# A change to a kernel

A Trainium2 kernel in Tile. Each change is traced through the code before it is run; then its result is given, and at the end why.

## The inputs

From the reference program:

~~~python
D_MODEL = 1024
BATCH = 1
SEQ = 1024
DEPTH = 1
POOL_WINDOWS = (2, 4, 8, 16)
POOL_WIDTH = D_MODEL // 2
POOL_GROUP = POOL_WIDTH // len(POOL_WINDOWS)
N_HEADS = 8
QK_NOPE = 64
QK_ROPE = 32
QK_HEAD = QK_NOPE + QK_ROPE
V_HEAD = 64
ATTN_WIDTH = N_HEADS * V_HEAD
Q_LORA = D_MODEL // 4
KV_LORA = D_MODEL // 8
MIX_WIDTH = POOL_WIDTH + ATTN_WIDTH
IN_SPLITS = (POOL_WIDTH, POOL_WIDTH, Q_LORA, KV_LORA, QK_ROPE, ATTN_WIDTH)
IN_WIDTH = sum(IN_SPLITS)
ROPE_THETA = 10000.0
Q_BLOCK = 128
EPS = 1e-6
kernel_name = "hybrid_pool_mla_adaln_encoder_layer"
_drawn_inputs = setup_inputs
def setup_inputs(seed: int = 0) -> dict:
    key = jax.random.key(seed)
    ks = jax.random.split(key, 20)
    L, D = DEPTH, D_MODEL
    nrm = lambda k, shape, fan: jax.random.normal(k, shape, jnp.float32) * fan ** -0.5
    gain = lambda k, shape: 1.0 + 0.05 * jax.random.normal(k, shape, jnp.float32)
    return {
        "x": jax.random.normal(ks[0], (BATCH, SEQ, D), jnp.float32),
        "c": jax.random.normal(ks[1], (BATCH, D), jnp.float32),
        "positions": jnp.tile(jnp.arange(SEQ, dtype=jnp.int32)[None, :], (BATCH, 1)),
        "ada_w": nrm(ks[2], (L, D, 3 * D), D) * 0.5,
        "ada_b": 0.02 * jax.random.normal(ks[3], (L, 3 * D), jnp.float32),
        "norm_g": gain(ks[4], (L, D)),
        "w_in": nrm(ks[5], (L, D, IN_WIDTH), D),
        "pool_w": nrm(ks[6], (L, len(POOL_WINDOWS), POOL_GROUP, POOL_GROUP), POOL_GROUP),
        "pool_scale": gain(ks[7], (L, POOL_WIDTH)),
        "g_q_lat": gain(ks[8], (L, Q_LORA)),
        "w_uq": nrm(ks[9], (L, Q_LORA, N_HEADS * QK_HEAD), Q_LORA),
        "g_kv_lat": gain(ks[10], (L, KV_LORA)),
        "w_ukv": nrm(ks[11], (L, KV_LORA, N_HEADS * (QK_NOPE + V_HEAD)), KV_LORA),
        "g_qnorm": gain(ks[12], (L, QK_HEAD)),
        "g_knorm": gain(ks[13], (L, QK_HEAD)),
        "w_out": nrm(ks[14], (L, MIX_WIDTH, D), MIX_WIDTH),
    }
def setup_inputs(seed=0):
    import zlib
    import numpy as np
    out = dict(_drawn_inputs(seed))
    spreads = {}
    factors = {'ada_b': 5.407,
     'norm_g': 5.913,
     'pool_scale': 8.0,
     'g_q_lat': 8.0,
     'w_uq': 4.902,
     'g_kv_lat': 8.0,
     'g_qnorm': 8.0,
     'g_knorm': 8.0}
    for name, (base, spread) in spreads.items():
        noise = np.random.default_rng([zlib.crc32(name.encode()), seed]).standard_normal(out[name].shape)
        drawn = base * np.exp(spread * noise) if base else spread * noise
        out[name] = __import__('jax').numpy.asarray(drawn.astype(out[name].dtype))
    for name, factor in factors.items():
        out[name] = (out[name] * factor).astype(out[name].dtype)
    return out
~~~

## The kernel

This version passes the check below. Parts that the changes do not touch are left out, as marked.

~~~python
from contextlib import ExitStack
import concourse.bass as bass
import concourse.tile as tile
from concourse import mybir
from concourse._compat import with_exitstack
from concourse.masks import make_identity
F32 = mybir.dt.float32
F32R = mybir.dt.float32r
F16 = mybir.dt.float16
I32 = mybir.dt.int32
AF = mybir.ActivationFunctionType
ALU = mybir.AluOpType
AX = mybir.AxisListType
PSUM = bass.MemoryType.PSUM
P = 128
S = 1024
D = 1024
NK = 8
H = 8
LAT = 416
HD = 96
HW = 97
VW = 130
EPS = 1e-6
WINDOWS = (2, 4, 8, 16)
MAGIC = 12582912.0
TWO_PI_PARTS = (6.28125, 0.001934051513671875, 1.255422830581665e-06, 2.430839973754928e-10)
INV_2PI = 0.15915494309189535
GC = 384
XH = 6
XS = (0, 1)
YX = (1, 2)
SMK = 0
SQ = 512
TBK = 4
YS = (8, 9, 10, 11, 12, 13)
NF = 6
LAG = 6
RR = (1,)
RS = 4
ONE = ()
GTG = ("xl5", "xh6", "xl6", "xh7")
RT = ("xh4", "xl4", "xh5", "xh1")
LN2 = 0.6931471805599453
SM_AB, SM_NG, SM_GL, SM_PS, SM_INV, SM_EDGE, SM_N = 0, 24, 32, 35, 39, 55, 119
@with_exitstack
def body(ctx, tc, small, cond, xT, ada_sc, ada_sh, ada_gt, w_lat, w_fm, pool_w, w_uq, w_ukv, gains, pos, w_out, out):
    nc = tc.nc
    V, A, G, T, SY = nc.vector, nc.scalar, nc.gpsimd, nc.tensor, nc.sync
    def f32(ap):
        return ap.bitcast(F32)
    cp = ctx.enter_context(tc.tile_pool(name="const", bufs=1))
    wp = ctx.enter_context(tc.tile_pool(name="wring", bufs=2))
    xp = ctx.enter_context(tc.tile_pool(name="xsplit", bufs=1))
    def const(shape, name, dt=F32):
        return cp.tile(shape, dt, tag=name, name=name)
# ... lines 57 to 69 left out
    ebias = const([P, 1], "ebias")
    V.memset(ebias, 6.0 * LN2)
    ab1 = const([P, NK], "ab1")
    a_col = const([P, NK], "a_col")
# ... lines 74 to 80 left out
    esc = const([P, 1], "esc")
    nesc = const([P, 1], "nesc")
    xh = [xp.tile([P, S], F32R, tag=f"xh{k}", name=f"xh{k}") for k in range(NK)]
    xl = [xp.tile([P, S], F32R, tag=f"xl{k}", name=f"xl{k}") for k in range(NK)]
    def mod_col(dst, w, cb):
        V.scalar_tensor_tensor(w, w, 1.0, cb, ALU.mult, ALU.mult, accum_out=dst)
    def rsqrt0(y, v):
        V.tensor_scalar(y.bitcast(I32), v.bitcast(I32), 1, None, ALU.logical_shift_right)
        V.tensor_scalar(y.bitcast(I32), y.bitcast(I32), -1.0, 1597463007.0, ALU.mult, ALU.add)
    def rsqrt_(tmp, dst, ssq, n, d):
        v, t = tmp[:, 0, :n], tmp[:, 1, :n]
        V.tensor_scalar(v, ssq, 1.0 / d, EPS, ALU.mult, ALU.add)
        rsqrt0(dst, v)
        for _ in range(3):
            V.tensor_tensor(t, dst, dst, ALU.mult)
            V.scalar_tensor_tensor(t, t, -0.5, v, ALU.mult, ALU.mult)
            V.scalar_tensor_tensor(dst, t, 1.5, dst, ALU.add, ALU.mult)
    pre = ctx.enter_context(ExitStack())
    bank = pre.enter_context(tc.tile_pool(name="psB", bufs=7, space=PSUM))
    smallp = pre.enter_context(tc.tile_pool(name="psC", bufs=1, space=PSUM))
    def bk(name):
        return bank.tile([P, 512], F32, tag="b", name=name)
    def sbk(name):
        return smallp.tile([P, 512], F32, tag="sm", name=name)
    fm_ps = {}
    def fm_weights(i):
        raw = wp.tile([P, NK, P], F32, tag="raw", name=f"fraw{i}")
        SY.dma_start(raw, w_fm[i])
        hi = wp.tile([P, NK, P], F32R, tag="whi", name=f"whi{i}")
        lo = wp.tile([P, NK, P], F32R, tag="wlo", name=f"wlo{i}")
        for k in range(NK):
            ak = a_col[:, k:k + 1]
            A.activation(hi[:, k, :], raw[:, k, :], AF.Copy, scale=ak)
            V.scalar_tensor_tensor(lo[:, k, :], raw[:, k, :], ak, f32(hi[:, k, :]), ALU.mult, ALU.subtract)
        return raw, hi, lo
    def fm_bias(i, pb):
        G.tensor_tensor(pb, pb, shift.unsqueeze(2).broadcast_to([P, NK, P]), ALU.mult)
        for n in (4, 2, 1):
            G.tensor_tensor(pb[:, :n], pb[:, :n], pb[:, n:2 * n], ALU.add)
        psb = sbk(f"psb{i}")
        T.matmul(psb[:, 0:1], pb[:, 0, :], ones[:, 0:1], start=True, stop=True)
        V.tensor_copy(bias_fm[:, i:i + 1], psb[:, 0:1])
    def fm_mm(i, hi, lo, k0=0, k1=NK):
        if k0 == 0:
            fm_ps[i] = [bk(f"fps{i}_{n}") for n in range(2)]
        ps = fm_ps[i]
        for k in range(k0, k1):
            for j, (w, x_) in enumerate(((hi, xh), (hi, xl), (lo, xh))):
                for n in range(2):
                    T.matmul(ps[n], w[:, k, :], x_[k][:, n * 512:(n + 1) * 512],
                             start=(k == 0 and j == 0), stop=(k == NK - 1 and j == 2))
        return ps
    fm_w = {}
    def fm_tile(i):
        if i not in fm_w:
            fm_w[i] = fm_weights(i)
        raw, hi, lo = fm_w.pop(i)
        if i + 1 < 12:
            fm_w[i + 1] = fm_weights(i + 1)
        ps = fm_mm(i, hi, lo)
        fm_bias(i, raw)
        return ps
    tab = ctx.enter_context(ExitStack())
    tb = tab.enter_context(tc.tile_pool(name="tab", bufs=1, side="right"))
    TA = tb.tile([P, NK, 32], F32, tag="TA", name="TA")
    TB = tb.tile([P, NK, 32], F32, tag="TB", name="TB")
    krr = tb.tile([P, NK, 32], F32, tag="krr", name="krr")
    rqk = tb.tile([P, 2, NK, H], F32, tag="rqk", name="rqk")
    up = ctx.enter_context(ExitStack())
    mp = up.enter_context(tc.tile_pool(name="mid", bufs=1, side="right"))
    lat = mp.tile([P, NK, LAT], F32, tag="lat", name="lat")
    rlat = mp.tile([P, 2, NK], F32, tag="rlat", name="rlat")
    gn = rb[:, 704:896].rearrange("p (i c) -> p i c", i=2)
    ggk = mp.tile([P, 64], F32, tag="ggk", name="ggk")
    gqr, gkr = gn[:, 0, 64:], gn[:, 1, 64:]
    KA = krr
    KB = mp.tile([P, NK, 32], F32, tag="KB", name="KB")
    pos_i = mp.tile([P, NK], I32, tag="pos_i", name="pos_i")
    posf = mp.tile([P, NK], F32, tag="posf", name="posf")
    wu_tags = ("wuqh", "wuql", "wkvh", "wkvl")
    with ExitStack() as pa:
        ap = pa.enter_context(tc.tile_pool(name="pA", bufs=1))
        cb = ap.tile([P, D], F32, tag="cb", name="cb")
        SY.dma_start(sm, small)
        SY.dma_start(cb, cond)
        A.activation(cb, cb, AF.Silu)
        wlh = [ap.tile([P, LAT], F32R, tag=f"wlh{k}", name=f"wlh{k}") for k in range(NK)]
        wll = [ap.tile([P, LAT], F32R, tag=f"wll{k}", name=f"wll{k}") for k in range(NK)]
        wlr = [ap.tile([P, LAT], F32, tag=f"wlr{k}", name=f"wlr{k}") for k in range(NK)]
        sumsq = ap.tile([P, S], F32, tag="sumsq", name="sumsq")
        a_raw = ap.tile([P, NK], F32, tag="a_raw", name="a_raw")
        sh_raw = ap.tile([P, NK], F32, tag="sh_raw", name="sh_raw")
        NT1 = 7
        lps = [bk(f"lps{t}") for t in range(NT1)]
        def lat_mm(ps, t, k, passes=(0, 1, 2)):
            ts_ = slice(t * P, (t + 1) * P)
            for i in passes:
                l, r = ((xh, wlh), (xh, wll), (xl, wlh))[i]
                T.matmul(ps[:, :LAT], l[k][:, ts_], r[k], start=(k == 0 and i == 0),
                         stop=(k == NK - 1 and i == 2))
        ascs = []
        for k in range(NK):
            pool, tag = (wp, "raw") if k in (0, 1, 6, 7) else (mp, wu_tags[k - 2])
            ascs.append(pool.tile([P, D], F32, tag=tag, name=f"asc{k}"))
        def lat_prep(k):
            xr = ap.tile([P, S], F32, tag="xr", name=f"xr{k}", bufs=3)
            asc = ascs[k]
            SY.dma_start(asc, ada_sc[k])
            if k == 0:
                V.tensor_scalar(ab1, adab_s[:, 8:16], 1.0, None, ALU.add)
            SY.dma_start(xr, xT[k])
            SY.dma_start(wlr[k], w_lat[k])
            mod_col(a_raw[:, k:k + 1], asc, cb)
            V.tensor_scalar(a_col[:, k:k + 1], a_raw[:, k:k + 1], ab1[:, k:k + 1], ng_s[:, k:k + 1],
                            ALU.add, ALU.mult)
            A.activation(xh[k], xr, AF.Copy)
            G.tensor_tensor(xl[k], xr, f32(xh[k]), ALU.subtract)
            A.activation(wlh[k], wlr[k], AF.Copy, scale=a_col[:, k:k + 1])
            V.scalar_tensor_tensor(wll[k], wlr[k], a_col[:, k:k + 1], f32(wlh[k]), ALU.mult, ALU.subtract)
            return xr
        def lat_sq(k, xr):
            if k == 0:
                A.activation(sumsq, xr, AF.Square)
            else:
                sq = ap.tile([P, S], F32, tag="sq", name=f"sq{k}", bufs=2)
                A.activation(sq, xr, AF.Square)
                for eng, c_ in ((V, slice(0, SQ)), (G, slice(SQ, S))):
                    eng.tensor_tensor(sumsq[:, c_], sumsq[:, c_], sq[:, c_], ALU.add)
        def small_loads():
            SY.dma_start(gn, gains)
            SY.dma_start(pos_i, pos)
        def tables():
            V.tensor_tensor(ggk, gn[:, 0, 0:64], gn[:, 1, 0:64], ALU.mult)
            gm = rb[:, 512:704].rearrange("p (i c) -> p i c", i=3)
            p2 = ap.tile([P, 4], F32, tag="p2", name="p2")
            for i, g_ in enumerate((ggk, gqr, gkr)):
                n = g_.shape[1]
                V.scalar_tensor_tensor(gm[:, i, :n], g_, -1.0, g_, ALU.mult, ALU.max)
                V.tensor_reduce(p2[:, i:i + 1], gm[:, i, :n], AX.X, ALU.max)
            V.tensor_scalar(p2[:, 0:3], p2[:, 0:3], 1e-15, 1e15, ALU.max, ALU.min)
            V.tensor_scalar(p2[:, 0:3].bitcast(I32), p2[:, 0:3].bitcast(I32), 0x7F800000, None, ALU.bitwise_and)
# ... lines 222 to 268 left out
        rsqrt_(ap.tile([P, 2, NK], F32, tag="rx", name="rx"), rstd, pst[:, :NK], NK, D)
# ... lines 270 to 273 left out
        for d in range(NK):
            if d < 4:
                ash = mp.tile([P, D], F32, tag=wu_tags[d], name=f"ash{d}")
            elif d < 7:
                ash = ap.tile([P, D], F32, tag="xr", name=f"ash{d}", bufs=3)
            else:
                ash = ap.tile([P, D], F32, tag="sq", name=f"ash{d}", bufs=2)
# ... lines 281 to 285 left out
        for t in range(NK):
            dg = ap.tile([P, P], F32, tag="dg", name=f"dg{t}", bufs=3)
# ... lines 288 to 295 left out
        lacc = ap.tile([P, LAT], F32, tag="lacc", name="lacc")
# ... lines 297 to 306 left out
        for t in range(NK):
            V.scalar_tensor_tensor(lat[:, t, :], lat[:, t, :], rstd[:, t:t + 1], lbias, ALU.mult, ALU.add)
            for j, (c0, c1) in enumerate(((0, 256), (256, 384))):
                jk = ap.tile([P, 256], F32, tag="ljk", name=f"ljk{t}{j}", bufs=2)
                A.activation(jk[:, :c1 - c0], lat[:, t, c0:c1], AF.Square, accum_out=lssq[:, j, t:t + 1])
        wuqh = mp.tile([P, 2, 768], F32R, tag="wuqh", name="wuqh")
        wuql = mp.tile([P, 2, 768], F32R, tag="wuql", name="wuql")
        wkvh = mp.tile([P, 1024], F32R, tag="wkvh", name="wkvh")
        wkvl = mp.tile([P, 1024], F32R, tag="wkvl", name="wkvl")
        for k in range(2):
            uqr = ap.tile([P, 768], F32, tag="xr", name=f"uqr{k}", bufs=3)
# ... lines 318 to 321 left out
        ukr = ap.tile([P, 1024], F32, tag="xr", name="ukr", bufs=3)
# ... lines 323 to 325 left out
        rsqrt_(cp.tile([P, 2, NK], F32, tag="rq", name="rq"), rlat[:, 0, :], lssq[:, 0, :], NK, 256)
        rsqrt_(cp.tile([P, 2, NK], F32, tag="rk", name="rk"), rlat[:, 1, :], lssq[:, 1, :], NK, 128)
        sqv = ap.tile([P, 512], F32, tag="sq", name="sqv", bufs=2)
# ... lines 329 to 339 left out
    qp = ctx.enter_context(tc.tile_pool(name="qkv", bufs=1, reuse_waits="tile"))
    QT = qp.tile([P, NK, H, HD], F32, tag="QT", name="QT")
    KT = qp.tile([P, NK, H, HD], F32, tag="KT", name="KT")
    VT = qp.tile([P, NK, H, VW], F16, tag="VT", name="VT")
    G.memset(VT[:, :, :, 64:65], 1.0)
    yp = [qp.tile([P, S], F32, tag="yp0", name="yp0")]
    upl = up.enter_context(tc.tile_pool(name="pU", bufs=1, side="right"))
    ssq = upl.tile([P, 2, NK, H], F32, tag="ssq", name="ssq")
    kr2 = upl.tile([P, NK], F32, tag="kr2", name="kr2")
    rkv = upl.tile([P, NK], F32, tag="rkv", name="rkv")
    V.tensor_scalar(rkv, rlat[:, 1, :], vsc, None, ALU.mult)
    def rope_key():
        V.tensor_tensor(KA, lat[:, :, 384:416], KA, ALU.mult)
        V.tensor_tensor(KB, lat[:, :, 384:416], KB, ALU.mult)
        V.tensor_tensor(krr[:, :, 0:16], KA[:, :, 0:16], KB[:, :, 16:32], ALU.subtract)
        V.tensor_tensor(krr[:, :, 16:32], KA[:, :, 16:32], KB[:, :, 0:16], ALU.add)
    def rb_mul(dst, ps):
        for n in range(2):
            V.tensor_tensor(dst[:, n * 512:(n + 1) * 512], ps[n], rb[:, n * 512:(n + 1) * 512], ALU.mult)
    def up_tr(t):
        pt = sbk(f"pt{t}")
        for j in range(3):
            T.transpose(pt[:, j * P:(j + 1) * P], lat[:, t, j * P:(j + 1) * P], ident)
        lth = upl.tile([P, 3, P], F32R, tag="lth", name=f"lth{t}", bufs=2)
        ltl = upl.tile([P, 3, P], F32R, tag="ltl", name=f"ltl{t}", bufs=2)
        p3 = pt[:, :384].rearrange("p (j c) -> p j c", j=3)
        A.activation(lth, p3, AF.Copy)
        V.tensor_tensor(ltl, p3, f32(lth), ALU.subtract)
        return lth, ltl
    def up_tok(t, lth, ltl):
        rq = rlat[:, 0, t:t + 1]
        rk = rlat[:, 1, t:t + 1]
        for n in range(2):
# ... lines 373 to 380 left out
            A.activation(pqv, pqv, AF.Square, scale=rq)
            V.tensor_reduce(ssq[:, 0, t, n * 4:n * 4 + 4], pqv, AX.X, ALU.add)
        pkv = []
        for n in range(2):
            pk = bk(f"pk{t}{n}")
            for i, (l, r) in enumerate(((lth, wkvh), (lth, wkvl), (ltl, wkvh))):
                T.matmul(pk, l[:, 2, :], r[:, n * 512:(n + 1) * 512], start=(i == 0), stop=(i == 2))
            pkv.append(pk.rearrange("p (h d) -> p h d", h=H))
        V.scalar_tensor_tensor(KT[:, t, :, 0:64], pkv[0], rk, ggk.unsqueeze(1).broadcast_to([P, H, 64]),
                               ALU.mult, ALU.mult)
        A.activation(pkv[0], pkv[0], AF.Square, scale=rk)
        V.tensor_reduce(ssq[:, 1, t, :], pkv[0], AX.X, ALU.add)
        A.activation(VT[:, t, :, 0:64], pkv[1], AF.Copy, scale=rkv[:, t:t + 1])
        V.scalar_tensor_tensor(VT[:, t, :, 65:129], pkv[1], rkv[:, t:t + 1], VT[:, t, :, 0:64],
                               ALU.mult, ALU.subtract)
        jk = upl.tile([P, 32], F32, tag="jk", name=f"jk{t}", bufs=2)
        A.activation(jk, lat[:, t, 384:416], AF.Square, accum_out=kr2[:, t:t + 1])
    def up_norm():
        V.tensor_tensor(ssq[:, 1], ssq[:, 1], kr2.unsqueeze(2).broadcast_to([P, NK, H]), ALU.add)
        tmp = upl.tile([P, 2, P], F32, tag="lth", name="rh", bufs=2)
        rsqrt_(tmp, rqk.rearrange("p a t h -> p (a t h)"), ssq.rearrange("p a t h -> p (a t h)"), 2 * NK * H, 96)
        V.tensor_scalar(rqk[:, 0], rqk[:, 0], 128.0 * HD ** -0.5, None, ALU.mult)
        V.tensor_scalar(rqk[:, 1], rqk[:, 1], ksc, None, ALU.mult)
# ... lines 404 to 409 left out
    for t in range(NK):
        if t == 2:
            fm_w[2] = fm_weights(2)
        nxt = up_tr(t + 1) if t + 1 < NK else None
        up_tok(t, *lt)
        lt = nxt
# ... lines 416 to 419 left out
    gp = ctx.enter_context(tc.tile_pool(name="gates", bufs=1, reuse_waits="tile"))
    yp += [gp.tile([P, S], F32, tag=f"yp{i}", name=f"yp{i}") for i in range(1, 4)]
    dpx = ctx.enter_context(ExitStack())
    dp = dpx.enter_context(tc.tile_pool(name="pD", bufs=1, side="right", reuse_waits="tile"))
    def pool_sums(gi, ps):
        w = WINDOWS[gi]
        u = dp.tile([P, S + 16], F32, tag="t0", name=f"u{gi}")
        G.memset(u[:, 0:8], 0.0)
        G.memset(u[:, S + 8:], 0.0)
        uc = u[:, 8:S + 8]
        rb_mul(uc, ps)
        A.activation(uc, uc, AF.Identity, bias=bias_fm[:, 2 * gi + 1:2 * gi + 2])
        s_ = gp.tile([P, S + 16], F32, tag="gT0", name=f"s{gi}_0")
        G.tensor_tensor(s_[:, 1:S + 15], u[:, 0:S + 14], u[:, 1:S + 15], ALU.add)
        lo_, m = 1, 1
        for lev in range(gi):
            n_ = gp.tile([P, S + 16], F32, tag=f"gT{1 - lev % 2}", name=f"s{gi}_{lev + 1}")
            l2, h2 = lo_ + m, S + 16 - lo_ - m
            G.tensor_tensor(n_[:, l2:h2], s_[:, l2 - m:h2 - m], s_[:, l2 + m:h2 + m], ALU.add)
            s_, lo_, m = n_, l2, m * 2
        hw = w // 2
        V.tensor_tensor(s_[:, 8:8 + hw], s_[:, 8:8 + hw], edge_s[:, gi * 16:gi * 16 + hw], ALU.mult)
        V.tensor_tensor(s_[:, S + 8 - hw:S + 8], s_[:, S + 8 - hw:S + 8],
                        edge_s[:, gi * 16 + 8:gi * 16 + 8 + hw], ALU.mult)
        sc = s_[:, 8:S + 8]
        V.scalar_tensor_tensor(sc, sc, 1.0 / w, uc, ALU.mult, ALU.subtract)
        dh = gp.tile([P, S], F32R, tag="gT2", name=f"dh{gi}")
        dl = gp.tile([P, S], F32R, tag="gT3", name=f"dl{gi}")
        A.activation(dh, sc, AF.Copy)
        V.tensor_tensor(dl, sc, f32(dh), ALU.subtract)
        return dh, dl
    def pool_map(gi, dh, dl):
        pwr = dp.tile([P, P], F32, tag="pwr", name=f"pwr{gi}")
        SY.dma_start(pwr, pool_w[gi])
        pwh = dp.tile([P, P], F32R, tag="pwh", name=f"pwh{gi}")
        pwl = dp.tile([P, P], F32R, tag="pwl", name=f"pwl{gi}")
# ... lines 456 to 464 left out
    def up_tail(t):
        V.tensor_tensor(QT[:, t], QT[:, t], rqk[:, 0, t, :].unsqueeze(2).broadcast_to([P, H, HD]), ALU.mult)
        V.tensor_tensor(KT[:, t, :, 0:64], KT[:, t, :, 0:64],
                        rqk[:, 1, t, :].unsqueeze(2).broadcast_to([P, H, 64]), ALU.mult)
        V.tensor_tensor(KT[:, t, :, 64:], krr[:, t, :].unsqueeze(1).broadcast_to([P, H, 32]),
                        rqk[:, 1, t, :].unsqueeze(2).broadcast_to([P, H, 32]), ALU.mult)
        ra = dp.tile([P, H, 32], F32, tag="ra", name=f"ra{t}")
        rbt = dp.tile([P, H, 32], F32, tag="rbt", name=f"rbt{t}")
        V.tensor_tensor(ra, QT[:, t, :, 64:], TA[:, t, :].unsqueeze(1).broadcast_to([P, H, 32]), ALU.mult)
        V.tensor_tensor(rbt, QT[:, t, :, 64:], TB[:, t, :].unsqueeze(1).broadcast_to([P, H, 32]), ALU.mult)
        V.tensor_tensor(QT[:, t, :, 64:80], ra[:, :, 0:16], rbt[:, :, 16:32], ALU.subtract)
        V.tensor_tensor(QT[:, t, :, 80:96], ra[:, :, 16:32], rbt[:, :, 0:16], ALU.add)
    pend = None
    for gi in range(4):
        if gi == 0:
            up_tail(0)
        else:
            rb_mul(yp[gi], fm_tile(2 * gi))
            A.activation(yp[gi], yp[gi], AF.Silu, bias=bias_fm[:, 2 * gi:2 * gi + 1])
        ps = fm_tile(2 * gi + 1) if gi else fm_ps[1]
        if pend is not None:
            pool_map(*pend)
        pend = (gi, *pool_sums(gi, ps))
        if gi:
            up_tail(2 * gi - 1)
# ... lines 490 to 492 left out
    def gate_tile(i, ps):
        gT[i] = gp.tile([P, S], F32, tag=f"gT{i}", name=f"gT{i}")
        rb_mul(gT[i], ps)
        A.activation(gT[i], gT[i], AF.Silu, bias=bias_fm[:, 8 + i:9 + i])
    gate_tile(0, fm_tile(8))
    ps = fm_tile(9)
    pool_map(*pend)
    gate_tile(1, ps)
    dpx.close()
    tab.close()
    dpx = ctx.enter_context(ExitStack())
    dp = dpx.enter_context(tc.tile_pool(name="pD2", bufs=1, side="right", reuse_waits="tile"))
    ep = ctx.enter_context(tc.tile_pool(name="pE", bufs=2, reuse_waits="tile"))
    qs, ks, mx = {}, {}, {}
    rs = [bk, bk]
    srcs = {}
    def src_init(b, tiles):
        srcs[b] = tiles
        for w in range(2):
            V.memset(tiles[w][:, :, :, 0:1], 0.0)
            V.memset(tiles[w][:, :, :, HW:], 0.0)
        V.memset(tiles[1][:, 0, :, 0:1], 1.0)
    def conv_hi(h, w, t0=0, t1=NK):
        V.tensor_copy(srcs[h % 2][w][:, 0, t0:t1, 1:HW], (QT, KT)[w][:, t0:t1, h, :])
    def conv_lo(h, w, eng, t0=0, t1=NK):
        s_ = srcs[h % 2][w]
        eng.tensor_tensor(s_[:, 1, t0:t1, 1:HW], (QT, KT)[w][:, t0:t1, h, :], s_[:, 0, t0:t1, 1:HW], ALU.subtract)
    def turn(h, w):
        if h == 0:
            d_ = (dp.tile([P, 2, S], F16, tag="t2", name="q0") if w == 0 else
                  dp.tile([P, 2, S], F16, tag="t3", name="k0"))
        else:
            d_ = xp.tile([P, 2, S], F16, tag=f"x{'hl'[w]}{h % 3}", name=f"{'qk'[w]}{h}")
        SY.dma_start_transpose(d_.rearrange("p a (t c) -> p (a t) c", c=P),
                               srcs[h % 2][w].rearrange("p a t c -> p (a t c)"))
        (qs, ks)[w][h] = (d_[:, 0], d_[:, 1])
    def prep_max(h, qt, n, r=None):
        if qt == 0 and n == 0:
            mx[h] = ep.tile([P, 4, 2], F32, tag="mx", name=f"mx{h}")
        ps = rs[n if r is None else r](f"rs{h}{qt}{n}")
        T.matmul(ps, qs[h][0][:HW, qt * P:(qt + 1) * P], ks[h][0][:HW, n * 512:(n + 1) * 512],
                 start=True, stop=True)
        V.tensor_reduce(mx[h][:, qt, n:n + 1], ps, AX.X, ALU.max)
    nms = {}
    def prep_nm(h):
        nms[h] = ep.tile([P, 4], F32R, tag="nm", name=f"nm{h}")
        V.tensor_reduce(nms[h], mx[h], AX.X, ALU.max, negate=True)
    def prep_row(h):
        nm = nms[h]
        ps = rs[0](f"row{h}")
        for i in range(4):
            T.matmul(ps[0:1, i * P:(i + 1) * P], nm[:, i:i + 1], identr, start=True, stop=True)
        A.activation(qs[h][0][0:1, 0:512], ps[0:1, :], AF.Copy)
    src_init(0, [dp.tile([P, 2, NK, P], F16, tag=f"t{w}", name=f"src0{w}") for w in range(2)])
    for w in (1, 0):
# ... lines 548 to 552 left out
    for j in range(8):
        ps = fm_mm(11, hi, lo, j, j + 1)
        if 2 <= j < 6:
            prep_max(0, j - 2, 0)
            prep_max(0, j - 2, 1)
        if j == 4:
            src_init(1, [xp.tile([P, 2, NK, P], F16, tag=f"x{a}3", name=f"src1{a}") for a in "hl"])
# ... lines 560 to 563 left out
        if j == 5:
            prep_nm(0)
        if j == 6:
            prep_row(0)
    fm_bias(11, raw)
    gT[3] = gp.tile([P, S], F32, tag="gT3", name="gT3")
    rb_mul(gT[3], ps)
    pre.close()
    ctx.enter_context(tc.manual_schedule())
    stp = ctx.enter_context(tc.tile_pool(name="psS", bufs=2, space=PSUM, reuse_waits="tile"))
    avp = ctx.enter_context(tc.tile_pool(name="psV", bufs=1, space=PSUM, reuse_waits="tile"))
    rsp = ctx.enter_context(tc.tile_pool(name="psR", bufs=1, space=PSUM, reuse_waits="tile"))
    rs[0] = lambda name: rsp.tile([P, 512], F32, tag="rx", name=name)
    rs[1] = lambda name: rsp.tile([P, 512], F32, tag="ry", name=name)
    jobs = [(h, st_ // 4, st_ % 4) for h in range(H) for st_ in range(8)]
    stt, pfs, pas, pts, bps = {}, {}, {}, {}, {}
    ring = [0]
    def a_tile(shape, name):
        pool, tag = ((xp, "xl5"), (xp, "xh6"), (xp, "xl6"), (xp, "xh7"),
                     (wp, "whi"), (wp, "wlo"), (wp, "whi"), (wp, "wlo"))[ring[0] % 8]
        ring[0] += 1
        return pool.tile(shape, F16, tag=tag, name=name)
    def scores(i, n):
        h, hf, j = jobs[i]
        if n == 0:
            if hf and j in RR:
                stt[i] = [rs[m](f"st{h}{hf}{j}") for m in range(2)]
            else:
                t_ = stp.tile([P, 2, 512], F32, tag="st", name=f"st{h}{hf}{j}")
                stt[i] = [t_[:, 0], t_[:, 1], t_]
        qh_, ql_ = qs[h]
        kh_, kl_ = ks[h]
        if hf == 0:
            kt = j * 2 + n
            for a, (l, r) in enumerate(((kh_, qh_), (kh_, ql_), (kl_, qh_))):
                T.matmul(stt[i][n], l[:HW, kt * P:(kt + 1) * P], r[:HW, 0:512], start=(a == 0), stop=(a == 2))
            return
        qt = 4 + j
        for a, (l, r) in enumerate(((qh_, kh_), (qh_, kl_), (ql_, kh_))):
            T.matmul(stt[i][n], l[:HW, qt * P:(qt + 1) * P], r[:HW, n * 512:(n + 1) * 512],
                     start=(a == 0), stop=(a == 2))
        if n == 0:
            bps[i] = ep.tile([P, 2], F32, tag="bp", name=f"bp{h}{j}")
        V.tensor_reduce(bps[i][:, n:n + 1], stt[i][n], AX.X, ALU.max)
        if n == 1:
            b_ = bps[i]
            V.tensor_scalar(b_[:, 0:1], b_[:, 0:1], b_[:, 1:2], nesc, ALU.max, ALU.mult)
            V.tensor_scalar(b_[:, 0:1], b_[:, 0:1], 6.0 * LN2, None, ALU.add)
    def expo(i):
        h, hf, j = jobs[i]
        pfs[i] = xp.tile([P, 2, 512], F32, tag=("xh4", "xl4", "xh5")[i % 3], name=f"p{h}{hf}{j}")
        st = stt.pop(i)
        bias = bps.pop(i)[:, 0:1] if hf else ebias
        if len(st) == 3:
            A.activation(pfs[i], st[2], AF.Exp, bias=bias, scale=esc)
        else:
            for n in range(2):
                A.activation(pfs[i][:, n], st[n], AF.Exp, bias=bias, scale=esc)
    def p_hi(i):
        h, hf, j = jobs[i]
        pas[i] = a_tile([P, 2, 2, 512], f"ph{h}{hf}{j}")
        A.activation(pas[i][:, 0], pfs[i], AF.Copy)
    def p_lo(i, eng, c_):
        eng.tensor_tensor(pas[i][:, 1, :, c_], pfs[i][:, :, c_], pas[i][:, 0, :, c_], ALU.subtract)
    def p_turn(i):
        h, hf, j = jobs[i]
        if hf:
            pts[i] = a_tile([P, 2 * NK, P], f"pt{h}{j}")
            SY.dma_start_transpose(pts[i], pas.pop(i).rearrange("p a n c -> p (a n c)"))
    avt = {}
    opair = {}
    def attend(i, n):
        h, hf, j = jobs[i]
        if j == 0 and n == 0:
            avt[0] = avp.tile([P, 2, 512], F32, tag="av", name=f"av{h}{hf}")
        def acc(qt, kt, hi, lo):
            o_ = avt[0][:, qt // 2, (qt % 2) * 256:(qt % 2) * 256 + 129]
            T.matmul(o_, hi, VT[:, kt, h, 0:129], start=kt == 0 and qt % 2 == 0, stop=False, skip_group_check=True)
            T.matmul(o_[:, 0:65], lo, VT[:, kt, h, 0:65], start=False, stop=kt == NK - 1, skip_group_check=True)
        if hf == 0:
            for qt in range(4):
                c_ = slice(qt * P, (qt + 1) * P)
                acc(qt, j * 2 + n, pas[i][:, 0, n, c_], pas[i][:, 1, n, c_])
            if n:
                pas.pop(i)
        else:
            for kt in range(4 * n, 4 * n + 4):
                acc(j, kt, pts[i][:, kt], pts[i][:, NK + kt])
    ovs = {}
    def out_copy(i):
        h, hf, _ = jobs[i]
        a4 = avt[0].rearrange("p b (i c) -> p (b i) c", i=2)
        ov = ovs[h, hf] = rb[:, hf * 512:hf * 512 + 260].rearrange("p (i c) -> p i c", i=4)
        A.activation(ov, a4[:, :, 64:129], AF.Copy)
        V.tensor_tensor(ov[:, :, 1:], a4[:, :, 0:64], ov[:, :, 1:], ALU.add)
    def out_norm(i):
        h, hf, _ = jobs[i]
        ov = ovs.pop((h, hf))
        rec = ep.tile([P, 4, 1], F32, tag="rec", name=f"rec{h}{hf}")
        V.tensor_scalar(rec, ov[:, :, 0:1], vsc, None, ALU.mult)
        V.reciprocal(rec, rec)
        if h % 2 == 0 and hf == 0:
            opair[0] = xp.tile([P, 2, 4, P], F32, tag="xl7", name=f"op{h}")
        V.tensor_tensor(opair[0][:, hf, :, (h % 2) * 64:(h % 2) * 64 + 64], ov[:, :, 1:],
                        rec.broadcast_to([P, 4, 64]), ALU.mult)
    last = []
    def out_tr(i, pt=None):
        h, hf, _ = jobs[i]
        pt = rs[0](f"yt{h}{hf}") if pt is None else pt
        for j in range(4):
            T.transpose(pt[:, j * P:(j + 1) * P], opair[0][:, hf, j, :], ident)
        c_ = slice(hf * 512, hf * 512 + 512)
        if h < H - 1:
            V.tensor_tensor(gT[h // 2][:, c_], pt, gT[h // 2][:, c_], ALU.mult)
        else:
            if hf == 0:
                last.append(dp.tile([P, S], F32, tag="t3", name="ylast"))
            V.tensor_copy(last[0][:, c_], pt)
    yh, yl = [None] * NK, [None] * NK
    yq, yk = [], []
    def y_split(k, halves=(0, 1), parts=(0, 1)):
        if not yq:
            yq.append(qp.tile([P, 6, S], F32R, tag="QT", name="yq"))
            yk.append(qp.tile([P, 6, S], F32R, tag="KT", name="yk"))
        if 0 in halves and 0 in parts and k < 6:
            t_, j = (yq, yk)[k // 3][0], 2 * (k % 3)
            yh[k], yl[k] = t_[:, j], t_[:, j + 1]
        elif 0 in halves and 0 in parts:
            pool, th, tl = ((xp, "xh0", "xl0"), (dp, "t1", "t2"))[k - 6]
            yh[k] = pool.tile([P, S], F32R, tag=th, name=f"yh{k}")
            yl[k] = pool.tile([P, S], F32R, tag=tl, name=f"yl{k}")
# ... lines 695 to 698 left out
        if 1 in parts:
            V.tensor_tensor(yl[k][:, c_], y[:, c_], f32(yh[k][:, c_]), ALU.subtract)
    ow = {}
    def out_load(d):
        raw = wp.tile([P, NK, P], F32, tag="raw", name=f"oraw{d}")
        SY.dma_start(raw, w_out[d])
        ow[d] = [raw]
    def out_split(d, halves=(0, 1), parts=(0, 1), eng=V):
        if 0 in halves and 0 in parts:
            for m, tag in enumerate(("whi", "wlo")):
                ow[d].append(xp.tile([P, NK, P], F32R, tag=f"x{'hl'[m]}{3 - d}", name=f"o{tag}{d}") if d < 2 else
                             wp.tile([P, NK, P], F32R, tag=tag, name=f"o{tag}{d}"))
        raw, hi, lo = ow[d]
        c_ = slice(halves[0] * 4, halves[-1] * 4 + 4)
        if 0 in parts:
            A.activation(hi[:, c_], raw[:, c_], AF.Copy)
        if 1 in parts:
            eng.tensor_tensor(lo[:, c_], raw[:, c_], f32(hi[:, c_]), ALU.subtract)
    gc = {}
    def gate_cols(d):
        agt = xp.tile([P, D], F32, tag=GTG[d % 4], name=f"agt{d}")
        SY.dma_start(agt, ada_gt[d])
        gc[d] = agt
    extra = {}
    XE = G
    def at(h, step, f, *a):
        extra.setdefault((h, step), []).append((f, a))
    at(4, 0, out_load, 0)
    at(4, 0, out_load, 1)
    for n in range(2):
        for part in range(2):
            for d in range(2):
                at(XH + d, XS[part] + 4 * n, out_split, d, (n,), (part,), XE)
            at(6 + n, YX[part] + 4 - 4 * n, y_split, 0, (n,), (part,))
    xr, ps = {}, {}
    def res_load(d):
        xr[d] = xp.tile([P, S], F32, tag=RT[d % 4], name=f"xres{d}")
        SY.dma_start(xr[d], xT[d])
    def new(d):
        if d % 3:
            t_ = stp.tile([P, 2, 512], F32, tag="st", name=f"ops{d}")
            ps[d] = [t_[:, 0], t_[:, 1]]
        else:
            ps[d] = [rs[n](f"ops{d}_{n}") for n in range(2)]
    def fill(d, k0, k1, ns=(0, 1)):
        hi, lo = ow[d][1:]
        for k in range(k0, k1):
            for j, (w_, y_) in enumerate(((hi, yh), (hi, yl), (lo, yh))):
                for n in ns:
                    T.matmul(ps[d][n], w_[:, k, :], y_[k][:, n * 512:(n + 1) * 512],
                             start=(k == 0 and j == 0), stop=(k == NK - 1 and j == 2))
    def out_end(d, n):
        c_ = slice(n * 512, n * 512 + 512)
        V.scalar_tensor_tensor(xr[d][:, c_], ps[d][n], gate[:, d:d + 1], xr[d][:, c_], ALU.mult, ALU.add)
        if d == NK - 1:
            SY.dma_start(out[d][:, c_], xr[d][:, c_])
        elif n:
            SY.dma_start(out[d], xr[d])
    at(7, 8, new, 0)
    for k in range(NF):
        at(7, 8 + k, fill, 0, k, k + 1)
    for k in range(1, 7):
        at(7, YS[k - 1], y_split, k)
    for i in range(len(jobs) + LAG + 1):
        live = i < len(jobs)
        h, step = i // 8, i % 8
        a_ = i - LAG
        av_ok = 0 <= a_ < len(jobs)
        do_max = live and step < 4 and h + 1 < H
        e_ = i - 1 if 0 <= i - 1 < len(jobs) else None
        if live:
            scores(i, 0)
        if do_max:
            prep_max(h + 1, step, 0, 1 if step in ONE else 0)
        if live and h + 2 < H and step < 4:
            c_ = (1 - step // 2, step % 2 * 4, step % 2 * 4 + 4)
            conv_hi(h + 2, *c_)
            conv_lo(h + 2, c_[0], G, *c_[1:])
            if step % 2:
                turn(h + 2, c_[0])
        if 0 <= a_ - 1 < len(jobs) and jobs[a_ - 1][2] == 3:
            out_norm(a_ - 1)
        if e_ is not None and jobs[e_][1] == 0:
            expo(e_)
        if 0 <= i - 2 < len(jobs):
            p_hi(i - 2)
            p_lo(i - 2, G, slice(0, GC))
        if e_ is not None and jobs[e_][1]:
            expo(e_)
        if live:
            scores(i, 1)
        if av_ok:
            attend(a_, 0)
        if 0 <= i - 3 < len(jobs):
            p_lo(i - 3, V, slice(GC, 512))
            pfs.pop(i - 3)
            p_turn(i - 3)
        if do_max:
            prep_max(h + 1, step, 1, 1)
            if step == 3:
                prep_nm(h + 1)
        if live and step == RS and h + 1 < H:
            prep_row(h + 1)
        if 0 <= a_ - 2 < len(jobs) and jobs[a_ - 2][2] == 3 and jobs[a_ - 2][0] % 2:
            out_tr(a_ - 2, None if live else stp.tile([P, 2, 512], F32, tag="st", name="yt7")[:, 0])
        if av_ok:
            attend(a_, 1)
            if jobs[a_][2] == 3:
                out_copy(a_)
        for f, a in extra.pop((min(h, H - 1), i - 8 * min(h, H - 1)), []):
            f(*a)
    assert not extra
    fill(0, NF, 7)
    out_tr(len(jobs) - 1, avp.tile([P, 2, 512], F32, tag="av", name="ytl")[:, 0])
    A.activation(gT[3], gT[3], AF.Silu, bias=bias_fm[:, 11:12])
    cb2 = dp.tile([P, D], F32, tag="t0", name="cb2")
    SY.dma_start(cb2, cond)
    A.activation(cb2, cb2, AF.Silu)
    V.tensor_tensor(gT[3], last[0], gT[3], ALU.mult)
    y_split(7)
    for d in range(2):
        res_load(d)
# ... lines 821 to 826 left out
    for d in range(NK):
        mod_col(gate[:, d:d + 1], gc.pop(d), cb2)
        if d + 4 < NK:
            gate_cols(d + 4)
        if d == 3:
            out_split(2)
    V.tensor_tensor(gate, gate, adab_s[:, 16:24], ALU.add)
    fill(1, 4, 8)
    for d in range(2, NK):
# ... lines 836 to 839 left out
        if d == 2:
# ... lines 841 to 847 left out
            continue
        for ns in ((0,), (1,)) if d == NK - 1 else ((0, 1),):
            fill(d, 0, 8, ns)
        if d + 1 < NK:
# ... lines 852 to 854 left out
_INV = [1.0, 0.5623413324356079, 0.3162277638912201, 0.17782793939113617, 0.10000000149011612,
# ... lines 856 to 858 left out
def _layout(x, c, positions, ada_w, ada_b, norm_g, w_in, pool_w, pool_scale, g_q_lat, w_uq,
            g_kv_lat, w_ukv, g_qnorm, g_knorm, w_out):
    import numpy as np
    def cols(v):
        return v.reshape(-1, P).T
    w = w_in[0]
    aw = ada_w[0]
# ... lines 866 to 893 left out
    )
    return {k: np.ascontiguousarray(v) for k, v in a.items()}
def kernel(**inputs):
    import numpy as _np
# ... lines 898 to 903 left out
    for name, a in arrays.items():
        feed[f"in_{name}"] = a
        args.append(nc.dram_tensor(f"in_{name}", a.shape, mybir.dt.from_np(a.dtype), kind="ExternalInput").ap())
    args.append(nc.dram_tensor("out_0_dram", (NK, P, S), F32, kind="ExternalOutput").ap())
    with _tile.TileContext(nc) as tc:
        body(tc, *args)
    r = _run(nc, [feed], core_ids=[0])
    return r.results[0]["out_0_dram"].reshape(D, S).T.reshape(1, S, D)
~~~

## The check

Each version is built for the chip and then run in the instruction-level simulator with its race detector on. The run must end, and the outputs must be finite and agree with the reference within bounds. A version can fail by a data race, a semaphore race, a deadlock, NaN or inf, wrong values, a read of memory that it has not written, or a refusal by the build. The simulator fills memory that was never written with NaN and refuses most reads of bytes that still belong to an earlier tile. Tile gives a tile its slot at its first write; tiles of one tag take their slots in the order in which the code first writes them, while other ready work may be reordered; a deadlock over slots is found when the kernel is built.

## Change 1, to the kernel above

~~~diff
--- before.py
+++ after.py
@@ -36,9 +36,9 @@
 YS = (8, 9, 10, 11, 12, 13)
 NF = 6
 LAG = 6
-RR = (1,)
-RS = 4
-ONE = ()
+RR = (2,)
+RSP = ((0, 1), (1, 0), (1, 1), (2, 0), (2, 1), (3, 0), (3, 1), (4, 0))
+YT = (2, 4)
 GTG = ("xl5", "xh6", "xl6", "xh7")
 RT = ("xh4", "xl4", "xh5", "xh1")
 LN2 = 0.6931471805599453
@@ -518,6 +518,8 @@
         s_ = srcs[h % 2][w]
         eng.tensor_tensor(s_[:, 1, t0:t1, 1:HW], (QT, KT)[w][:, t0:t1, h, :], s_[:, 0, t0:t1, 1:HW], ALU.subtract)
     def turn(h, w):
+        if w == 0 and h > 1:
+            G.memset(srcs[h % 2][0][:, 0, 0:4, 0:1], 0.0)
         if h == 0:
             d_ = (dp.tile([P, 2, S], F16, tag="t2", name="q0") if w == 0 else
                   dp.tile([P, 2, S], F16, tag="t3", name="k0"))
@@ -529,7 +531,7 @@
     def prep_max(h, qt, n, r=None):
         if qt == 0 and n == 0:
             mx[h] = ep.tile([P, 4, 2], F32, tag="mx", name=f"mx{h}")
-        ps = rs[n if r is None else r](f"rs{h}{qt}{n}")
+        ps = (rs[n] if r is None else r)(f"rs{h}{qt}{n}")
         T.matmul(ps, qs[h][0][:HW, qt * P:(qt + 1) * P], ks[h][0][:HW, n * 512:(n + 1) * 512],
                  start=True, stop=True)
         V.tensor_reduce(mx[h][:, qt, n:n + 1], ps, AX.X, ALU.max)
@@ -537,6 +539,11 @@
     def prep_nm(h):
         nms[h] = ep.tile([P, 4], F32R, tag="nm", name=f"nm{h}")
         V.tensor_reduce(nms[h], mx[h], AX.X, ALU.max, negate=True)
+    def turn_max(h):
+        s_ = srcs[h % 2][0]
+        V.tensor_reduce(s_[:, 0, 0:4, 0], mx[h], AX.X, ALU.max, negate=True)
+        SY.dma_start_transpose(qs[h][0][:, 0:512].rearrange("p (t c) -> p t c", c=P),
+                               s_[:, 0, 0:4, :].rearrange("p t c -> p (t c)"))
     def prep_row(h):
         nm = nms[h]
         ps = rs[0](f"row{h}")
@@ -577,16 +584,22 @@
     rs[1] = lambda name: rsp.tile([P, 512], F32, tag="ry", name=name)
     jobs = [(h, st_ // 4, st_ % 4) for h in range(H) for st_ in range(8)]
     stt, pfs, pas, pts, bps = {}, {}, {}, {}, {}
-    ring = [0]
-    def a_tile(shape, name):
-        pool, tag = ((xp, "xl5"), (xp, "xh6"), (xp, "xl6"), (xp, "xh7"),
-                     (wp, "whi"), (wp, "wlo"), (wp, "whi"), (wp, "wlo"))[ring[0] % 8]
+    rings = {"a": [0, (xp, "xl5"), (xp, "xh6"), (xp, "xl6"), (xp, "xh7"), (wp, "whi")],
+             "t": [0, (wp, "wlo"), (wp, "wlo"), (dp, "t2"), (dp, "t3")]}
+    def a_tile(r, shape, name):
+        ring = rings[r]
+        pool, tag = ring[1 + ring[0] % (len(ring) - 1)]
         ring[0] += 1
         return pool.tile(shape, F16, tag=tag, name=name)
+    alt = [0]
+    def rr(name):
+        alt[0] ^= 1
+        return rs[alt[0]](name)
     def scores(i, n):
         h, hf, j = jobs[i]
         if n == 0:
             if hf and j in RR:
+                bps[i] = ep.tile([P, 2], F32, tag="bp", name=f"bp{h}{j}")
                 stt[i] = [rs[m](f"st{h}{hf}{j}") for m in range(2)]
             else:
                 t_ = stp.tile([P, 2, 512], F32, tag="st", name=f"st{h}{hf}{j}")
@@ -602,8 +615,12 @@
         for a, (l, r) in enumerate(((qh_, kh_), (qh_, kl_), (ql_, kh_))):
             T.matmul(stt[i][n], l[:HW, qt * P:(qt + 1) * P], r[:HW, n * 512:(n + 1) * 512],
                      start=(a == 0), stop=(a == 2))
-        if n == 0:
-            bps[i] = ep.tile([P, 2], F32, tag="bp", name=f"bp{h}{j}")
+        if len(stt[i]) == 3:
+            if n:
+                bps[i] = ep.tile([P, 2], F32, tag="bp", name=f"bp{h}{j}")
+                V.tensor_reduce(bps[i][:, 0:1], stt[i][2], AX.XY, ALU.max)
+                V.tensor_scalar(bps[i][:, 0:1], bps[i][:, 0:1], nesc, 6.0 * LN2, ALU.mult, ALU.add)
+            return
         V.tensor_reduce(bps[i][:, n:n + 1], stt[i][n], AX.X, ALU.max)
         if n == 1:
             b_ = bps[i]
@@ -621,14 +638,14 @@
                 A.activation(pfs[i][:, n], st[n], AF.Exp, bias=bias, scale=esc)
     def p_hi(i):
         h, hf, j = jobs[i]
-        pas[i] = a_tile([P, 2, 2, 512], f"ph{h}{hf}{j}")
+        pas[i] = a_tile("a", [P, 2, 2, 512], f"ph{h}{hf}{j}")
         A.activation(pas[i][:, 0], pfs[i], AF.Copy)
     def p_lo(i, eng, c_):
         eng.tensor_tensor(pas[i][:, 1, :, c_], pfs[i][:, :, c_], pas[i][:, 0, :, c_], ALU.subtract)
     def p_turn(i):
         h, hf, j = jobs[i]
         if hf:
-            pts[i] = a_tile([P, 2 * NK, P], f"pt{h}{j}")
+            pts[i] = a_tile("t", [P, 2 * NK, P], f"pt{h}{j}")
             SY.dma_start_transpose(pts[i], pas.pop(i).rearrange("p a n c -> p (a n c)"))
     avt = {}
     opair = {}
@@ -669,7 +686,7 @@
     last = []
     def out_tr(i, pt=None):
         h, hf, _ = jobs[i]
-        pt = rs[0](f"yt{h}{hf}") if pt is None else pt
+        pt = rr(f"yt{h}{hf}") if pt is None else pt
         for j in range(4):
             T.transpose(pt[:, j * P:(j + 1) * P], opair[0][:, hf, j, :], ident)
         c_ = slice(hf * 512, hf * 512 + 512)
@@ -764,12 +781,14 @@
         h, step = i // 8, i % 8
         a_ = i - LAG
         av_ok = 0 <= a_ < len(jobs)
-        do_max = live and step < 4 and h + 1 < H
+        rsu = [RSP.index((step, p_)) if live and h + 1 < H and (step, p_) in RSP else None for p_ in range(2)]
         e_ = i - 1 if 0 <= i - 1 < len(jobs) else None
         if live:
             scores(i, 0)
-        if do_max:
-            prep_max(h + 1, step, 0, 1 if step in ONE else 0)
+        if rsu[0] is not None:
+            prep_max(h + 1, *divmod(rsu[0], 2), rr)
+            if rsu[0] == 7:
+                turn_max(h + 1)
         if live and h + 2 < H and step < 4:
             c_ = (1 - step // 2, step % 2 * 4, step % 2 * 4 + 4)
             conv_hi(h + 2, *c_)
@@ -793,14 +812,14 @@
             p_lo(i - 3, V, slice(GC, 512))
             pfs.pop(i - 3)
             p_turn(i - 3)
-        if do_max:
-            prep_max(h + 1, step, 1, 1)
-            if step == 3:
-                prep_nm(h + 1)
-        if live and step == RS and h + 1 < H:
-            prep_row(h + 1)
-        if 0 <= a_ - 2 < len(jobs) and jobs[a_ - 2][2] == 3 and jobs[a_ - 2][0] % 2:
-            out_tr(a_ - 2, None if live else stp.tile([P, 2, 512], F32, tag="st", name="yt7")[:, 0])
+        if rsu[1] is not None:
+            prep_max(h + 1, *divmod(rsu[1], 2), rr)
+            if rsu[1] == 7:
+                turn_max(h + 1)
+        y_ = next((a_ - YT[hf] for hf in (0, 1) if 0 <= a_ - YT[hf] < len(jobs) and
+                   jobs[a_ - YT[hf]][1:] == (hf, 3) and jobs[a_ - YT[hf]][0] % 2), None)
+        if y_ is not None:
+            out_tr(y_, None if live else stp.tile([P, 2, 512], F32, tag="st", name="yt7")[:, 0])
         if av_ok:
             attend(a_, 1)
             if jobs[a_][2] == 3:
~~~

### Trace

1. Hunks in order.
 - Constants: `RR` goes from (1,) to (2,). `RS` and `ONE` go; `RSP` (eight places) and `YT` come.
 - `turn`: adds a GpSimd memset of column 0 of `srcs[h % 2][0]`, token tiles 0 to 3.
 - `prep_max`: `r` becomes a function that yields a PSUM tile.
 - `turn_max`: new. It reduces into F16 column 0 of `srcs[h % 2][0]` and re-transposes four blocks into `qs[h][0][:, 0:512]`.
 - `a_tile`: one ring of 8 becomes ring "a" (xl5, xh6, xl6, xh7, whi) and ring "t" (wlo, wlo, t2, t3). `rr` alternates rx and ry.
 - `scores`: `bps` is allocated elsewhere; one XY reduce covers both banks of an `st` tile.
 - Main loop: `prep_max` moves by `RSP`, `turn_max` replaces `prep_nm` plus `prep_row`, and `out_tr` moves by `YT`.

2. `scores` and `bps`. Does every reader find its tile? At j=2, `bps[i] = ep.tile(...)` at n==0 comes before the per-bank reduces. For the other hf=1 jobs, `len(stt[i]) == 3`, so n=0 returns and n=1 allocates and fills column 0. `expo` pops `bps` in the next iteration. At j=2 the tiles of j=1 and j=2 are live together, which is two slots with bufs=2; j=0 was released by `expo` one iteration earlier. The XY reduce takes [P,2,512] in PSUM to [P,1], one PSUM input. The fused `nesc` multiply and 6·LN2 add equals the former pair of instructions. This part closes.

3. rx and ry. `RSP` puts unit 0 at step 0 and unit 7 at (4, 0), so `prep_max` ends at step 4. The j=2 score tiles take rx and ry at step 6 and are read by `expo` at step 7. The next head's first unit is at step 0 part 1, after that. Each `prep_max` matmul has its reduce right behind it, so each bank is released promptly.

4. `out_tr`. With `YT[0]`=2 and local job 3: i = 8h+3+6+2 = 8h+11. With `YT[1]`=4 and local job 7: i = 8h+17. `out_norm` for those jobs runs at 8h+10 and 8h+14, both earlier. The next `opair` tile (xl7) is first written at 8(h+1)+10 = 8h+18, after 8h+17. For h=7, hf=0 falls at i=67, not live, so it takes an `st` tile and leaves the rx and ry held by `new` at i=64 alone. For hf=1, 73 exceeds the last i=70, and the line after the loop does it. No fault here.

5. Rings. Ring "a": `pas[i]` is first written in iteration i+2 and its predecessor is job i-5. If hf=0, that one's last `attend` is in iteration i+1; if hf=1, its `p_turn` is earlier still. Ring "t": four tiles a head, each read by `attend` three iterations after its turn and reused eight jobs later. First trip: `pts[6]` takes t2 at iteration 9 and `pts[7]` takes t3 at iteration 10. q0 and k0 are last read by `scores(7, 1)` at iteration 7. Sizes agree: 2·2·512·2 = 4096 bytes, 16·128·2 = 4096, 2·1024·2 = 4096.

6. Values of `turn_max`. Does the source still hold head h+1's queries at head h, step 4? The conversions running in head h write `srcs[(h+2) % 2]`, the other pair, so yes. Column 0 is outside `1:HW`, and the memset in `turn` clears the old -max before head h+3 is turned. Row 0 of K hi is 1.0 by `src_init`. The old path also ended in F16 in row 0, so the rounding is alike. The reduce into F16 is a max, not a sum; whether the builder objects to that the Trainium skill does not say.

7. Lifetime of the source tiles. `turn_max` makes an access to `srcs` later than any before: formerly `srcs[1]` was last touched by `turn(7, 0)` at head 5 step 3 (i=43). Now `turn_max(7)` runs at head 6, step 4 (i=52), since h+1=7 < H and `RSP[7]` is (4, 0). Which memory is it? `src_init(1, [xp.tile(..., tag=f"x{a}3", ...) for a in "hl"])` gives `srcs[1][0]` tag xh3, in a pool with bufs=1. Who else takes xh3? `out_split` with d=0: `tag=f"x{'hl'[m]}{3 - d}"` is xh3 and xl3. Its time: `at(XH + d, XS[part] + 4 * n, out_split, ...)` with XH=6, XS=(0,1), d=0, part=0, n=0 is (6, 0), the end of i=48. The diff leaves XH and XS alone.

8. Following that overlap. At i=48 `A.activation(hi[:, c_], raw[:, c_], AF.Copy)` is the first write of the new xh3 tile. The single slot is released only when every accessor of `srcs[1][0]` is done, and those now include the reduce and the transpose at i=52. So the ACT instruction of i=48 waits for instructions of i=52.

9. Can i=52 be reached without it? The scheduling is manual here, and the Trainium skill states that ScalarE's queue is strict FIFO, so all later ACT work stands behind that copy: `expo(48)` in iteration 49, then `expo(49)` in iteration 50. The `st` pool has two buffers. Jobs 48 and 49 fill them, and `scores(50, 0)` needs the slot of job 48, freed only by `expo(48)`. TensorE runs matmuls in program order, so the `prep_max(7, ...)` matmuls of iterations 50 to 52 stand behind `scores(50, 0)`. The `turn_max(7)` reduce needs all eight columns of `mx[7]`, hence those matmuls. Cycle: ACT copy (48) → `turn_max(7)` (52) → `prep_max` (50 to 52) → `scores(50, 0)` → `expo(48)` → behind the ACT copy (48).

10. Could the slot be handed over early instead, making this a stale read? Releases depend on all accessors of a tile, so the wait is kept and the result is a cycle over slots, not an access to another tile's bytes. xl3 has no such late access, and `srcs[0]` lies in pD2 tags t0 and t1, whose later users (`cb2`, `yh[7]`) come after the loop.

11. Weighing: buffers, banks, rings and values of the rest close. One fault is certain on every schedule: xh3 is wanted at i=48 while its old tile is used until i=52, and the engines between are in order. The forecast is a deadlock over a slot, most likely found when the kernel is built.

Verdict before the run: it deadlocks (chance of passing: 5 in 100).

### Result

The version deadlocked.

~~~text
DeadlockException: Deadlock detected!
Tile owhi0_4149 (needed by I-4151, InstActivation from kernel.py::731) is waiting for a slot of tag 'xh3' of pool 'xsplit' (bufs=1); all of that tag's slots are held by src1h_2279.
Tile st602_4192 (needed by I-4193, InstMatmult from kernel.py::612) is waiting for a slot of tag 'st' of pool 'psS' (bufs=2); all of that tag's slots are held by st600_4114, st601_4152.
If the tiles on a line above must be live at the same time, raise bufs= for their tag or give some of them another tag.
  line 927, in kernel: with _tile.TileContext(nc) as tc:
~~~

## Trying a fix

Steps 7 to 9: owhi0_4149 wants xh3, held by src1h_2279; st602_4192 waits behind st600_4114 and st601_4152. Swapping the two splits' heads supplies a late xh3 use. Same slip: ylast takes t3 at i=67, before pts[63]'s attend at i=69; t1 is already free.

~~~diff
--- before.py
+++ after.py
@@ -695,5 +695,5 @@
         else:
             if hf == 0:
-                last.append(dp.tile([P, S], F32, tag="t3", name="ylast"))
+                last.append(dp.tile([P, S], F32, tag="t1", name="ylast"))
             V.tensor_copy(last[0][:, c_], pt)
     yh, yl = [None] * NK, [None] * NK
@@ -746,5 +746,5 @@
         for part in range(2):
             for d in range(2):
-                at(XH + d, XS[part] + 4 * n, out_split, d, (n,), (part,), XE)
+                at(XH + 1 - d, XS[part] + 4 * n, out_split, d, (n,), (part,), XE)
             at(6 + n, YX[part] + 4 - 4 * n, y_split, 0, (n,), (part,))
     xr, ps = {}, {}
~~~

At i=48 the split of d=1 takes xh2, whose query tile was last read at i=47. The split of d=0 now starts at i=56, after turn_max(7), and ends at i=61, before fill at i=64. Tag t1 passes from the key source to ylast, then to yh[7] after the last multiply has read ylast; sizes are 4096 bytes. The risk is a late slot or value fault that the build's deadlock hid, or a t1 use in a left-out line. Chance of passing: 84 in 100.

The patched version passed the check.

The run confirms that the two hunks together pass; neither was run alone, so the `t1` hunk is not proven necessary, and the patched version was not run on a chip. The hunk on `ylast` changes its tag. The hunk on the splits changes no tag: it puts the first write of the new `xh3` tile after `turn_max(7)`. All of change 1 stays; the split of d=0 only comes eight iterations later and that of d=1 eight earlier. By the code, exchanging the tags of the two splits in `out_split` would also do for `xh3`.

## Why change 1 failed

A `bufs=1` slot passes on only when every accessor of its tile is done. Change 1 adds `turn_max(7)` at i=52, and the split at i=48 waits for it. Under the manual schedule, ScalarE's written order, the two slots of `st` and TensorE's program order turn that wait into a cycle. In the original kernel the source tile was last touched by `turn(7, 0)` at i=43, and `prep_row` wrote only `qs`, so the split at i=48 met a free slot.

The second cycle follows from reading the code; no run shows it alone. VectorE's copy into `ylast` at i=67 waits for the last tile of ring "t". `y_split(4)` stands behind that copy on VectorE, and `fill(0, 4, 5)` at i=68 needs its `yl[4]`. TensorE reaches `attend(63, ...)`, the read that would free the slot, only after that fill. Before the change no ring used `t2` or `t3`: `k0` was last read at i=7, long before `ylast`. With `t1` the copy waits for the key source, last read by `turn(6, 1)` at i=33, and `yh[7]` comes after the multiply that reads `ylast`.

On a chip. The build stops while the instructions are being ordered, so no program exists and nothing reaches a chip.

The trace in hindsight. Steps 7 to 9 decided it; they rest on no left-out lines.

Step 11 goes too far where it says "buffers, banks, rings and values of the rest close". Step 5 tested the first trip of ring "t" and the reuse inside the ring, but not its last trip against the later tiles of its tags. Step 4's "No fault here" missed it too: the `out_tr` that it places at i=67 is the one that first writes `ylast`. The patched version has `ylast` in `t1`, but no run tested that hunk alone.

The doubt in step 6 about the F16 max is settled for the check by the patched version, which keeps that reduce and passed.

To carry over. When a change adds a later access to a tile, or puts a tag into a ring, list every later tile that must take the same slot, up to the last trip, and check that its first write does not stand, on in-order engines, ahead of work that the last access needs.
